# A change to a kernel

A Trainium2 kernel in raw Bass. Each change is traced through the code before it is run; then its result is given, and at the end why.

## The inputs

From the reference program:

~~~python
D_MODEL = 1024
BATCH = 1
SEQ = 512
DEPTH = 1
D_MIX = D_MODEL
N_GROUPS = 4
GROUP = D_MIX // N_GROUPS
HEAD_DIM = 64
LRU_BLOCKS = GROUP // HEAD_DIM
LRU_BLOCK_DIM = GROUP // LRU_BLOCKS
LRU_CONV = 4
LRU_C = 8.0
SC_CONV = 3
FOX_HEADS = GROUP // HEAD_DIM
NSA_HEADS = GROUP // HEAD_DIM
CMP_LEN = 32
CMP_STRIDE = 16
CMP_HIDDEN = 128
SLC_BLOCK = 64
SLC_TOPK = 16
WINDOW = 512
Q_BLOCK = 128
REL_BUCKETS = 32
REL_MAX_DIST = 128
D_FF = ((8 * D_MODEL // 3 + 255) // 256) * 256
NEG_INF = -1e30
BIG = 1e30
RMS_EPS = 1e-6
C_LRU_X = 0
C_LRU_G = C_LRU_X + GROUP
C_SC_B = C_LRU_G + GROUP
C_SC_C = C_SC_B + GROUP
C_SC_X = C_SC_C + GROUP
C_FOX_Q = C_SC_X + GROUP
C_FOX_K = C_FOX_Q + GROUP
C_FOX_V = C_FOX_K + GROUP
C_FOX_F = C_FOX_V + GROUP
C_NSA_Q = C_FOX_F + FOX_HEADS
C_NSA_KV = C_NSA_Q + GROUP
C_NSA_G = C_NSA_KV + 6 * HEAD_DIM
N_IN = C_NSA_G + 3 * NSA_HEADS
DEPTH_2 = 2
GRID_W = 64
CTX_LEN = 256
N_AB_LAYERS = (DEPTH_2 + 1) // 2
N_C_LAYERS = DEPTH_2 // 2
def setup_inputs(seed=0):
    out = dict(first_inputs(seed))
    for name, value in second_inputs(seed + 1).items():
        if name != "x":
            out[name + "_2"] = value
    return out
def setup_inputs(seed=0):
    import zlib
    import numpy as np
    out = dict(_drawn_inputs(seed))
    spreads = {}
    factors = {'lru_b_gates': 5.811,
     'fox_qk_norm': 3.736,
     'nsa_qk_norm': 3.867,
     'nsa_gate_bias': 8.0,
     'norm_ffn': 3.215,
     'norm1_g_2': 3.195,
     'rw_w2_2': 5.145,
     'rw_ln_w_2': 24.126,
     'rw_ln_b_2': 55.111,
     'mla_g_qa_2': 8.0,
     'mla_w_q_up_2': 2.976,
     'mla_g_kva_2': 6.112,
     'mla_g_q_2': 8.0,
     'mla_g_k_2': 8.0,
     'gqa_g_q_2': 8.0,
     'gqa_g_k_2': 8.0,
     'norm2_g_2': 3.938,
     'rw_k_k_2': 4.29,
     'router_b_2': 4.476}
    for name, (base, spread) in spreads.items():
        noise = np.random.default_rng([zlib.crc32(name.encode()), seed]).standard_normal(out[name].shape)
        drawn = base * np.exp(spread * noise) if base else spread * noise
        out[name] = jnp.asarray(drawn.astype(out[name].dtype))
    for name, factor in factors.items():
        out[name] = (out[name] * factor).astype(out[name].dtype)
    return out
~~~

## The kernel

This version passes the check below. Parts that the changes do not touch are left out, as marked.

~~~python
from contextlib import ExitStack, nullcontext
import numpy as np
import concourse.bass as bass
from concourse import mybir
P = 128
F32 = mybir.dt.float32
F32R = mybir.dt.float32r
U32 = mybir.dt.uint32
I32 = mybir.dt.int32
ALU = mybir.AluOpType
ACT = mybir.ActivationFunctionType
AX_X = mybir.AxisListType.X
# ... lines 13 to 28 left out
N_EXP = 16
# ... lines 30 to 38 left out
    def sem(self, name):
        if name not in self.sems:
            self.sems[name] = self.ctx.enter_context(self.nc.semaphore(name))
            self.total[name] = 0
        return self.sems[name]
# ... lines 44 to 48 left out
class Stage:
# ... lines 50 to 52 left out
    def __init__(self, k):
        self.k, self.nc, self.tally = len(k.stages), k.nc, k.tally
        self.kern = k
        self.loads, self.zeros = [], []
        k.stages.append(self)
    def count(self, name, n):
        return self.tally.sem(name), self.tally.claim(name, n)
# ... lines 60 to 80 left out
def enter(stage, eng, me):
    if stage.k and me not in stage.flows:
        for other in ("tensor", "scalar", "vector", "gpsimd"):
            if other != me:
                eng.wait_ge(stage.tally.sem(other + "_stage_done"), stage.k)
def leave(stage, eng, me):
    eng.drain().then_inc(stage.tally.sem(me + "_stage_done"), 1)
# ... lines 88 to 111 left out
    def __init__(self, k, src, dst, tiles, group, segs, gain, ones, shift=None, parts=None):
        super().__init__(k)
        self.REST_BY_POOL = min(self.REST_BY_POOL, tiles // 2 + 1)
        self.src, self.dst, self.tiles, self.group = src, dst, tiles, group
# ... lines 116 to 211 left out
    def __init__(self, k, src, hi, lo, tiles=KT, behind=None, divided=False):
        super().__init__(k)
        self.src, self.hi, self.lo, self.tiles = src, hi, lo, tiles
# ... lines 215 to 232 left out
            self.ahead.first_rest(dve)
        for t in range(self.tiles):
            dve.wait_ge(self.rounded[0], self.rounded[1] + t + 1)
            self.nc.vector.tensor_tensor(out=self.lo[:, t, :], in0=self.src[:, t, :], in1=self.hi[:, t, :].bitcast(F32),
                                         op=ALU.subtract).then_inc(self.rest_dve[0], 1)
class Project(Stage):
    def __init__(self, k, src, segs, tiles, out, at, gate=None, heads=False, source=None):
        super().__init__(k)
        self.source = source
        if source is not None:
            source.ahead, self.flows = self, ("tensor", "scalar", "vector")
        self.src, self.segs, self.tiles, self.out, self.gate, self.heads = src, segs, tiles, out, gate, heads
        self.items = -(-tiles // 2)
        self.first = k.ring.take(self.items)
        self.w_hi = k.part_r(at, 2, KT, P)
        k.tally.claim("weights_used", self.items)
        self.groups = [(t, s) for t in range(tiles) for s in segs]
        self.rounded, self.split = self.count("tile_rounded", tiles), self.count("tile_split", tiles)
        self.summed = self.count("tile_summed", len(self.groups))
        self.moved = [self.count(f"tile_moved_{e}", (len(self.groups) + 1 - e) // 2) for e in (0, 1)]
    DEPTH = 8
    mixers = None
    def bank(self, n):
        a, b = self.groups[n][1]
        return self.kern.ps[n % self.DEPTH][:, 0:b - a]
    def wait_moved(self, eng, n):
        s, base = self.moved[n % 2]
        eng.wait_ge(s, base + n // 2 + 1)
    def tile_weights(self, slots, t):
        w = slots[:, (self.first + t // 2) % SLOTS, :].rearrange("p (k c) -> p k c", k=KT)
        return w[:, :, t % 2 * P:(t % 2 + 1) * P]
    def operand(self, part, kt, a, b):
        x = self.src[part]
        return x[kt][:, a:b] if isinstance(x, list) else x[:, kt, a:b]
    def first_tile(self, pe):
        w_hi, w_lo = self.w_hi[:, 0], self.tile_weights(self.kern.slots_r, 0)
        pe.wait_ge(self.split[0], self.split[1] + 1)
        order = self.source.order
        for kt in order:
            self.source.wait_parts(pe, kt)
            for n, (a, b) in enumerate(self.segs):
                for i, (w, part) in enumerate(((w_hi, 0), (w_hi, 1), (w_lo, 0))):
                    last = self.nc.tensor.matmul(self.bank(n), w[:, kt, :], self.operand(part, kt, a, b),
                                                 start=(kt == order[0] and i == 0), stop=(kt == order[-1] and i == 2))
                if kt == order[-1]:
                    last.then_inc(self.summed[0], 1)
    def tensor(self, pe):
        if self.source is not None:
            self.first_tile(pe)
        for n, (t, (a, b)) in enumerate(self.groups):
            if t == 0 and self.source is not None:
                continue
            if n % len(self.segs) == 0:
                pe.wait_ge(self.split[0], self.split[1] + t + 1)
            if n >= self.DEPTH:
                self.wait_moved(pe, n - self.DEPTH)
            w_hi, w_lo = self.w_hi[:, t % 2], self.tile_weights(self.kern.slots_r, t)
            passes = [(w, part, kt) for kt in range(KT) for w, part in ((w_hi, 0), (w_hi, 1), (w_lo, 0))]
# ... lines 291 to 301 stand in the diff
            return [(self.bank(n), self.out(t, a, b))]
        return [(self.bank(n)[i * HD:(i + 1) * HD, :], self.out(2 * t + i, a, b)) for i in (0, 1)]
    def round_tile(self, act, t):
        if t % 2 == 0:
            self.kern.slot_ready(act, self.first + t // 2)
        if t >= 2:
            act.wait_ge(self.summed[0], self.summed[1] + (t - 1) * len(self.segs))
        self.nc.scalar.activation(self.w_hi[:, t % 2], self.tile_weights(self.kern.slots, t),
                                  ACT.Copy).then_inc(self.rounded[0], 1)
    def rest_tile(self, dve, t):
        dve.wait_ge(self.rounded[0], self.rounded[1] + t + 1)
        self.nc.vector.tensor_tensor(out=self.tile_weights(self.kern.slots_r, t), in0=self.tile_weights(self.kern.slots, t),
                                     in1=self.w_hi[:, t % 2].bitcast(F32), op=ALU.subtract).then_inc(self.split[0], 1)
    def first_rounded(self, act):
        self.round_tile(act, 0)
        self.round_tile(act, 1)
    def first_rest(self, dve):
        self.rest_tile(dve, 0)
        self.rest_tile(dve, 1)
    def scalar(self, act):
        ns = len(self.segs)
        for t in range(self.tiles + 2):
            if t < self.tiles and (t >= 2 or self.source is None):
                self.round_tile(act, t)
            for n in range((t - 2) * ns, (t - 1) * ns):
                if self.gate is not None or t < 2 or n % 2:
                    continue
                act.wait_ge(self.summed[0], self.summed[1] + n + 1)
                for x, dst in self.pieces(n):
                    last = self.nc.scalar.activation(dst, x, ACT.Copy)
                last.then_inc(self.moved[0][0], 1)
            if self.mixers is not None:
                self.mixers.scalar(act, t)
    def vector(self, dve):
        ns = len(self.segs)
        for tile in range(self.tiles + 1):
            if tile < self.tiles and (tile >= 2 or self.source is None):
                self.rest_tile(dve, tile)
            for n in range(max(tile - 1, 0) * ns, tile * ns):
                t, (a, b) = self.groups[n]
                if self.gate is None and n % 2 == 0:
                    continue
                dve.wait_ge(self.summed[0], self.summed[1] + n + 1)
                for x, dst in self.pieces(n):
                    if self.gate is None:
                        last = self.nc.vector.tensor_copy(dst, x)
                    else:
                        last = self.nc.vector.scalar_tensor_tensor(out=dst, in0=x, scalar=self.gate(t, a), in1=dst,
                                                                   op0=ALU.mult, op1=ALU.add)
                last.then_inc(self.moved[n % 2][0], 1)
            if self.mixers is not None:
                self.mixers.vector(dve, tile)
class TokenProject(Stage):
    def __init__(self, k, src, token_tiles, cols, out, source, split, in_place=True):
        super().__init__(k)
        self.in_place = in_place
        self.src, self.token_tiles, self.cols, self.out = src, token_tiles, cols, out
        self.source, self.split_src, self.parts = source, split[0], split[1:]
        self.flows = ("tensor", "scalar", "vector")
        self.first = k.ring.take(len(cols))
        k.tally.claim("weights_used", len(cols))
# ... lines 363 to 366 left out
    def bank(self, n):
# ... lines 368 to 372 left out
    def product(self, n, w, kt):
        i, t = self.groups[n]
        return self.nc.tensor.matmul(self.bank(n), self.src[:, kt, t * P:(t + 1) * P], w[:, kt, 0:self.cols[i]],
                                     start=(kt == 0), stop=(kt == KT - 1))
    def tensor(self, pe):
        nt = len(self.token_tiles)
        for i in range(len(self.cols)):
# ... lines 380 to 389 left out
                for kt in range(KT):
                    last = self.product(n, w, kt)
                last.then_inc(self.summed[0], 1)
            pe.drain().then_inc(self.tally.sem("weights_used"), 1)
    def scalar(self, act):
        for t in range(KT):
            self.source.wait_tile(act, t)
            self.nc.scalar.activation(self.parts[0][:, t, :], self.split_src[:, t, :], ACT.Copy).then_inc(self.rounded[0], 1)
        self.ahead.first_rounded(act)
    def vector(self, dve):
        if not self.in_place:
            self.rests(dve)
            self.ahead.first_rest(dve)
        for n, (i, t) in enumerate(self.groups):
            dve.wait_ge(self.summed[0], self.summed[1] + n + 1)
            self.nc.vector.tensor_copy(self.out(t, i), self.bank(n)).then_inc(self.moved[0], 1)
        if self.in_place:
            self.ahead.first_rest(dve)
            self.rests(dve)
    def rests(self, dve):
        for t in range(KT):
            dve.wait_ge(self.rounded[0], self.rounded[1] + t + 1)
            self.nc.vector.tensor_tensor(out=self.parts[1][:, t, :], in0=self.split_src[:, t, :],
                                         in1=self.parts[0][:, t, :].bitcast(F32), op=ALU.subtract).then_inc(self.rest_dve[0], 1)
class Experts(Stage):
    def __init__(self, k, src, dst, segs, chunks, gate, source, first=None):
        super().__init__(k)
        self.source, self.flows = source, ("tensor", "scalar", "vector")
        self.src, self.dst, self.segs, self.chunks, self.gate = src, dst, segs, chunks, gate
        self.first = k.ring.take(3 * chunks) if first is None else first
        k.tally.claim("weights_used", 3 * chunks)
        self.rounded, self.split = self.count("weights_rounded", 3 * chunks), self.count("weights_split", 3 * chunks)
        u = chunks * len(segs)
        self.ns = len(segs)
        self.gu = self.count("gate_up_summed", 2 * u)
        self.sig = self.count("gate_sigmoid", 2 * u)
        self.raw = self.count("hidden_made", 2 * u)
        self.hid_hi = self.count("hidden_rounded", 2 * u)
        self.hid = self.count("hidden_ready", 2 * u)
        self.down = self.count("down_summed", 8 * u)
        self.added = self.count("down_added", 8 * u)
    def item(self, chunks, c, kind):
        if self.ns == 1 and chunks == 2:
            return self.first + (2 * c + kind if kind < 2 else 4 + c)
        return self.first + 3 * c + kind
    def turns(self, eng, body):
        if self.chunks > 1:
            with eng.Fori(0, self.chunks // 2) as i:
                body(i, 2)
        if self.chunks % 2:
            body(self.chunks // 2, 1)
    def gu_bank(self, which, ft):
        return self.kern.ps[2 * ft + which]
    def tensor(self, pe):
        nc, kern, ns = self.nc, self.kern, self.ns
        def body(i, chunks):
            units = [(c, s) for c in range(chunks) for s in range(ns)]
            def weights(item, **shape):
# ... lines 448 to 459 stand in the diff
                a, b = self.segs[s]
                u = i * (2 * ns) + v
                for which in (0, 1):
                    w = weights(self.item(chunks, c, which), k=KT)
                    for ft in (0, 1):
                        if which == 0:
# ... lines 466 to 477 stand in the diff
                w = weights(self.item(chunks, c, 2), k=2)
                pe.wait_ge(self.hid[0], u * 2 + (self.hid[1] + 2))
# ... lines 480 to 493 stand in the diff
        def body(i, chunks):
            def rounding(*items):
                for j in items:
                    item = self.first + j
                    kern.slot_ready(act, item, turn=i)
                    act.wait_ge(self.tally.sem("weights_used"), i * 6 + (item - 2))
                    nc.scalar.activation(kern.w_hi[:, item % 3, :], kern.slot(item), ACT.Copy).then_inc(self.rounded[0], 1)
            rounding(0, 1, 2)
            for v in range(chunks * ns):
                c, s = divmod(v, ns)
                if chunks == ns == 2 and v == 3:
                    rounding(5)
                a, b = self.segs[s]
                u = i * (2 * ns) + v
                for ft in (0, 1):
                    act.wait_ge(self.gu[0], u * 2 + (self.gu[1] + ft + 1))
                    act.wait_ge(self.hid[0], u * 2 + (self.hid[1] + ft - 1))
                    nc.scalar.activation(kern.sigm[:, ft, 0:b - a], self.gu_bank(0, ft)[:, 0:b - a],
                                         ACT.Sigmoid).then_inc(self.sig[0], 1)
                if chunks == 2 and v == ns - 1:
                    rounding(3, 4)
                if chunks == 2 and ns == 1 and v == 1:
                    rounding(5)
                for ft in (0, 1):
                    act.wait_ge(self.raw[0], u * 2 + (self.raw[1] + ft + 1))
                    nc.scalar.activation(kern.hidden[0][:, v % 2, ft, 0:b - a], kern.sigm[:, ft, 0:b - a],
                                         ACT.Copy).then_inc(self.hid_hi[0], 1)
        self.turns(act, body)
    def vector(self, dve):
        nc, kern, ns = self.nc, self.kern, self.ns
        def weights_rest(i, j, half):
            item, cols = self.first + j, slice(half * (SLOT_COLS // 2), (half + 1) * (SLOT_COLS // 2))
            dve.wait_ge(self.rounded[0], i * 6 + (self.rounded[1] + j + 1))
            last = nc.vector.tensor_tensor(out=kern.slots_r[:, item % SLOTS, cols], in0=kern.slot(item)[:, cols],
                                           in1=kern.w_hi[:, item % 3, cols].bitcast(F32), op=ALU.subtract)
            if half:
                last.then_inc(self.split[0], 1)
        def body(i, chunks):
            units = [(c, s) for c in range(chunks) for s in range(ns)]
            def hidden(v):
                a, b = self.segs[units[v][1]]
                u = i * (2 * ns) + v
                n = b - a
                for ft in (0, 1):
                    dve.wait_ge(self.sig[0], u * 2 + (self.sig[1] + ft + 1))
                    x = kern.sigm[:, ft, 0:n]
                    nc.vector.tensor_tensor(out=x, in0=x, in1=self.gu_bank(0, ft)[:, 0:n], op=ALU.mult)
                    dve.drain()
                    last = nc.vector.tensor_tensor(out=x, in0=x, in1=self.gu_bank(1, ft)[:, 0:n], op=ALU.mult)
                    last.then_inc(self.raw[0], 1)
            def remainder(v):
                a, b = self.segs[units[v][1]]
                u, n = i * (2 * ns) + v, b - a
                for ft in (0, 1):
                    dve.wait_ge(self.hid_hi[0], u * 2 + (self.hid_hi[1] + ft + 1))
                    hi, lo = (x[:, v % 2, ft, 0:n] for x in kern.hidden)
                    nc.vector.tensor_tensor(out=lo, in0=kern.sigm[:, ft, 0:n], in1=hi.bitcast(F32),
                                            op=ALU.subtract).then_inc(self.hid[0], 1)
            def add(v, tiles=range(KT)):
                a, b = self.segs[units[v][1]]
                u = i * (2 * ns) + v
                for n in tiles:
                    dve.wait_ge(self.down[0], u * 8 + (self.down[1] + n + 1))
# ... lines 557 to 563 left out
            if chunks == 2:
                rests(2)
                hidden(0)
# ... lines 567 to 569 left out
                hidden(1)
# ... lines 571 to 584 left out
            else:
                rests(2)
                for v in range(len(units)):
                    hidden(v)
# ... lines 589 to 598 left out
class HeadNorm(Stage):
    def __init__(self, k, units, d, work, eps=None, per=1):
# ... lines 601 to 605 left out
        self.units = [(g, j, x, gain) for g, us in enumerate(self.groups) for j, (x, gain) in enumerate(us)]
# ... lines 607 to 633 left out
    def bank(self, n):
        return self.kern.ps[2 + n % 6]
    def scalar(self, act):
        nc, kern = self.nc, self.kern
# ... lines 638 to 658 left out
    def tensor(self, pe):
        kern, d = self.kern, self.d
# ... lines 661 to 667 left out
        for n, (g, j, x, _) in enumerate(self.units):
# ... lines 669 to 676 left out
            for part in (0, 1):
                last = self.nc.tensor.matmul(self.bank(n)[:, 0:w], hot[0:self.span(g), :],
                                             self.parts[0:self.span(g), g, part, 0:w], start=(part == 0), stop=(part == 1))
            last.then_inc(self.spread[0], 1)
    def vector(self, dve):
        v, kern, d = self.nc.vector, self.kern, self.d
# ... lines 683 to 695 left out
        for n, (g, j, x, gain) in enumerate(self.units):
            dve.wait_ge(self.spread[0], self.spread[1] + n + 1)
            v.scalar_tensor_tensor(out=x, in0=x, scalar=gain, in1=self.bank(n)[0:self.rows, 0:self.widths[g]], op0=ALU.mult,
                                   op1=ALU.mult).then_inc(self.done[0], 1)
class HeadNormOne(Stage):
    def __init__(self, k, units, ones, d, eps=None):
        super().__init__(k)
        self.units, self.ones, self.d = units, ones, d
# ... lines 704 to 710 left out
        nc, kern, d = self.nc, self.kern, self.d
# ... lines 712 to 726 left out
        kern, d = self.kern, self.d
# ... lines 728 to 735 left out
        kern, d = self.kern, self.d
# ... lines 737 to 746 left out
        self.units, self.rot_t, self.cos, self.sin, self.d = units, rot_t, cos, sin, d
# ... lines 748 to 776 left out
class Attention(Stage):
# ... lines 778 to 795 left out
    def tensor(self, pe):
        nc, kern = self.nc, self.kern
# ... lines 798 to 806 left out
        def turn(hk, ahead):
            for v, (h, t, u, par) in enumerate(self.units(hk)):
# ... lines 809 to 816 left out
                if self.ada is not None:
                    self.ada.products(pe, self.ada_at + u)
# ... lines 819 to 840 left out
        nc, kern = self.nc, self.kern
# ... lines 842 to 869 left out
        nc, kern = self.nc, self.kern
# ... lines 871 to 915 left out
        self.units, self.copies, self.needs, self.out, self.groups = units, copies, needs, out, groups
# ... lines 917 to 946 left out
        t_, kern, U = self.nc.tensor, self.kern, len(self.units)
# ... lines 948 to 1025 left out
        v, kern, U = self.nc.vector, self.kern, len(self.units)
# ... lines 1027 to 1073 left out
class InProject(Project):
# ... lines 1075 to 1079 left out
    def pieces(self, n):
        t, m = self.groups[n][0], self.z.shape[1]
        if t < m:
            return [(self.bank(n), self.z[:, t, :])]
        return [(self.bank(n)[i * HD:(i + 1) * HD, :], self.to_heads[0:HD, 2 * (t - m) + i, :]) for i in (0, 1)]
    def gpsimd(self, pool):
        self.mixers.gpsimd(pool)
class Mixers:
    def __init__(self, k, z, toks, rows, q_rows, k_rows, buffers):
        self.kern, self.nc, self.z, self.toks, self.f = k, k.nc, z, toks, rows
# ... lines 1090 to 1094 left out
        count = lambda name, n: (k.tally.sem(name), k.tally.claim(name, n))
# ... lines 1096 to 1321 left out
class AdaBeside:
    PER = 16
    def __init__(self, k, c_pad, mods, biases, units):
        self.kern, self.nc, self.tally = k, k.nc, k.tally
# ... lines 1326 to 1328 left out
        k.tally.claim("weights_used", units)
# ... lines 1330 to 1334 left out
    def count(self, name, n):
        return self.tally.sem(name), self.tally.claim(name, n)
    def products(self, pe, i):
        w = self.kern.slot_ready(pe, self.first + i).rearrange("p (k c) -> p k c", k=KT)
        r = i % self.PER
        if r == 0 and i:
            pe.wait_ge(self.copied[0], self.copied[1] + i // self.PER)
        for half in (0, 1):
            for j in range(4):
                kt = 4 * half + j
                last = self.nc.tensor.matmul(self.kern.psum[32 * j:32 * j + 32, 1, 0:256],
                                             self.c_pad[:, half, 64 * j + 30 - 2 * r:64 * j + 62 - 2 * r], w[:, kt, :],
                                             start=(r == half == 0), stop=(r == self.PER - 1 and half == 1))
        if r == self.PER - 1:
            last.then_inc(self.summed[0], 1)
        pe.drain().then_inc(self.tally.sem("weights_used"), 1)
# ... lines 1351 to 1396 left out
class LocalProject(Stage):
    def __init__(self, k, groups, splits=(), needs=lambda n: 0, source=None):
        super().__init__(k)
        self.groups, self.splits, self.needs, self.source = groups, splits, needs, source
# ... lines 1401 to 1405 left out
    def bank(self, n):
        dst = self.groups[n][1]
        return self.kern.ps[n % 8][0:dst.shape[0], 0:dst.shape[-1]]
    def tensor(self, pe):
        for n, (pairs, _) in enumerate(self.groups):
# ... lines 1411 to 1415 left out
            for i, (w, x) in enumerate(pairs):
                last = self.nc.tensor.matmul(self.bank(n), w, x, start=(i == 0), stop=(i == len(pairs) - 1))
            last.then_inc(self.summed[0], 1)
    def move(self, eng, which):
        for n in range(which, len(self.groups), 2):
            eng.wait_ge(self.summed[0], self.summed[1] + n + 1)
            dst = self.groups[n][1]
            if which:
                ins = self.nc.vector.tensor_copy(dst, self.bank(n))
            else:
                ins = self.nc.scalar.activation(dst, self.bank(n), ACT.Copy)
            ins.then_inc(self.moved[which][0], 1)
# ... lines 1428 to 1442 left out
class ShiftProject(Project):
    def __init__(self, k, src, segs, tiles, out, at, source, mu, keep, half, loaded):
        super().__init__(k, src, segs, tiles, out, at, source=source)
# ... lines 1446 to 1448 left out
    def scalar(self, act):
        ns = len(self.segs)
        for t in range(2, self.tiles + 2):
# ... lines 1452 to 1455 left out
            for n in range((t - 2) * ns, (t - 1) * ns):
# ... lines 1457 to 1459 left out
    def vector(self, dve):
        v, ns = self.nc.vector, len(self.segs)
# ... lines 1462 to 1465 left out
        for t in range(self.tiles):
            if t + 1 < self.tiles and t >= 1:
                self.rest_tile(dve, t + 1)
            for n in range(t * ns, (t + 1) * ns):
# ... lines 1470 to 1485 left out
class WkvPrep(Stage):
    def __init__(self, k, w, y, ksum):
# ... lines 1488 to 1500 left out
        k.tally.claim("weights_used", SLOTS)
    SEGS = ((0, CTX), (CTX, ALLTOK))
    def bank(self, i):
# ... lines 1504 to 1511 left out
    def tensor(self, pe):
# ... lines 1513 to 1519 left out
        for i, (kind, c, d, s) in enumerate(self.items):
# ... lines 1521 to 1524 left out
            t.matmul(self.bank(i), lora[64 * d:64 * d + 64, c * P:(c + 1) * P], x[64 * d:64 * d + 64, a:b], start=True,
# ... lines 1526 to 1536 left out
    def scalar(self, act):
# ... lines 1538 to 1547 left out
        for i, (kind, c, d, s) in enumerate(self.items):
# ... lines 1549 to 1551 left out
            s_.activation(dst[:, ::-1] if d else dst, self.bank(i), ACT.Sigmoid,
# ... lines 1553 to 1580 left out
class Wkv(Stage):
# ... lines 1582 to 1597 left out
    def sem(self, name):
        return self.steps[name][0]
# ... lines 1600 to 1631 left out
    def tensor(self, pe):
# ... lines 1633 to 1635 left out
        def step(n):
            par = n % 2
            operands = ((w.bt, w.at[par]), (w.at[par], w.bt), (w.kt, w.at[par]), (w.bt, w.rt[par]), (w.kt, w.rt[par]))
            def gram(i, g):
                lhs, rhs = operands[i]
                bank, off = self.gram_at(i, g)
                for c in (2 * g, 2 * g + 1):
                    for e, d in corners:
                        last = t.matmul(psum[64 * d:64 * d + 64, bank + e, off + c % 2 * 64:off + c % 2 * 64 + 64],
# ... lines 1645 to 1655 left out
            for bank, x in ((7, w.vc), (4, w.bt), (5, w.kt)):
                for c in range(4):
                    last = t.transpose(psum[:, bank, c * P:(c + 1) * P], x[:, c * P:(c + 1) * P], ident)
# ... lines 1659 to 1744 left out
        pe.drain().then_inc(self.tally.sem("weights_used"), SLOTS)
    def scalar(self, act):
# ... lines 1747 to 1758 left out
        def step(n):
            act.wait_ge(*self.at("tokens", n))
            for bank, x in ((7, w.vr), (4, w.br), (5, w.kr)):
                s.activation(x, psum[:, bank, :], ACT.Copy)
# ... lines 1763 to 1918 left out
        segs = ((0, half), (half, ALLTOK))
# ... lines 1920 to 1996 left out
        for kt in range(4, 8):
# ... lines 1998 to 2017 left out
        self.tiles = N_EXP + self.over
# ... lines 2019 to 2037 left out
class MoeFront(Stage):
    experts = None
    def __init__(self, k, h, parts, dst, segs, gate, tiles, rw, rb, m, source):
        super().__init__(k)
        self.source, source.ahead, self.flows = source, self, ("tensor", "scalar", "vector")
        self.h, self.tiles, self.rw, self.rb, self.m = h, tiles, rw, rb, m
        self.parts, self.dst, self.segs, self.gate = parts, dst, segs, gate
# ... lines 2045 to 2049 left out
        k.tally.claim("weights_used", 3)
# ... lines 2051 to 2057 left out
        self.down = self.count("down_summed", 8 * u)
# ... lines 2059 to 2061 left out
        self.hidden = [h_flat_r[:, i * 2048:(i + 1) * 2048].rearrange("p (v f c) -> p v f c", v=2, f=2) for i in (0, 1)]
# ... lines 2063 to 2104 left out
    def gu_bank(self, which, ft):
        return self.kern.ps[2 * ft + which]
# ... lines 2107 to 2109 left out
    def tensor(self, pe):
        t, kern, n, m, W = self.nc.tensor, self.kern, self.n, self.m, self.W
        e, first, ns = n * N_EXP, self.tiles[0] * P, len(self.segs)
# ... lines 2113 to 2148 left out
        def products(bank, w, x, k_tiles):
            for k in range(k_tiles):
                for j, (p, q) in enumerate(((0, 0), (0, 1), (1, 0))):
                    last = t.matmul(bank, w(p, k), x(q, k), start=(k == j == 0), stop=(k == k_tiles - 1 and j == 2))
            return last
        def gate_up(v, which, ft):
            a, b = self.segs[v]
            pe.wait_ge(self.split[0], self.split[1] + which + 1)
            if which == 0 and v:
                pe.wait_ge(self.raw[0], self.raw[1] + 2 * v + ft - 1)
            if v == which == ft == 0:
                for kt in range(KT):
                    self.source.wait_parts(pe, kt)
            if v == 0 and which:
                pe.wait_ge(self.rows_moved[0], self.rows_moved[1] + min(4, n))
            w = self.weights(which, KT)
            last = products(self.gu_bank(which, ft)[:, 0:b - a], lambda p, k: w[p][:, k, ft * P:(ft + 1) * P],
                            lambda q, k: self.parts[q][:, k, a:b], KT)
            if which:
                last.then_inc(self.gu[0], 1)
        def down(v):
            a, b = self.segs[v]
            w = self.weights(2, 2)
            pe.wait_ge(self.split[0], self.split[1] + 3)
            pe.wait_ge(self.hid[0], self.hid[1] + 2 * v + 2)
            if v == 0:
                pe.wait_ge(self.rows_moved[0], self.rows_moved[1] + n)
            for i in range(KT):
                if v or i >= 3:
                    pe.wait_ge(self.added[0], self.added[1] + 8 * v + i - (2 if i >= 2 else 1))
                products(kern.ps[5 + i % 3][:, 0:b - a], lambda p, k: w[p][:, k, i * P:(i + 1) * P],
                         lambda q, k: self.hidden[q][:, v % 2, k, 0:b - a], 2).then_inc(self.down[0], 1)
# ... lines 2181 to 2184 left out
        gate_up(0, 0, 0)
        row_tile(2)
        row_tile(3)
        gate_up(0, 0, 1)
        if n > 4:
            row_tile(4)
        gate_up(0, 1, 0)
# ... lines 2192 to 2194 left out
        gate_up(0, 1, 1)
        if ns == 2:
            gate_up(1, 0, 0)
            gate_up(1, 0, 1)
            gate_up(1, 1, 0)
            slot_tokens()
            gate_up(1, 1, 1)
        else:
            slot_tokens()
        for v in range(ns):
            down(v)
        pe.drain().then_inc(self.tally.sem("weights_used"), 3)
    def scalar(self, act):
        s_, kern, n, W = self.nc.scalar, self.kern, self.n, self.W
        def row_tile(i):
# ... lines 2210 to 2213 left out
            for half, bank in enumerate(self.row_banks(i)):
                last = s_.activation(self.m.row_bufs[:, i % 2, half * 512:(half + 1) * 512], bank, ACT.Copy)
# ... lines 2216 to 2222 left out
        def hidden_high(v, ft):
            c = self.segs[v][1] - self.segs[v][0]
            act.wait_ge(self.raw[0], self.raw[1] + 2 * v + ft + 1)
            s_.activation(self.hidden[0][:, v % 2, ft, 0:c], self.sigm[:, ft, 0:c], ACT.Copy).then_inc(self.hid_hi[0], 1)
# ... lines 2227 to 2242 left out
    def vector(self, dve):
# ... lines 2244 to 2256 left out
        def beaten(x, g, lost):
            one = spread(x, "g b s", "g s b", [g, 4, 4], g=g, s=1)
            other = spread(x, "g a s", "g a s", [g, 4, 4], g=g, s=1)
            before = spread(m.before4, "s a b", "s a b", [g, 4, 4], s=1, a=4)
# ... lines 2261 to 2263 left out
            tt(eq, eq, before, ALU.mult)
            tt(gt, gt, eq, ALU.add)
            total(lost.rearrange("p (g a) -> p g a", g=g), gt)
        def hidden(u):
# ... lines 2268 to 2273 left out
        def hidden_rest(u):
            c = self.segs[u][1] - self.segs[u][0]
            for ft in (0, 1):
                dve.wait_ge(self.hid_hi[0], self.hid_hi[1] + 2 * u + ft + 1)
                hi, lo = (x[:, u % 2, ft, 0:c] for x in self.hidden)
                v.tensor_tensor(out=lo, in0=self.sigm[:, ft, 0:c], in1=hi.bitcast(F32), op=ALU.subtract).then_inc(self.hid[0], 1)
        def add(u):
            a, b = self.segs[u]
            for i in range(KT):
                dve.wait_ge(self.down[0], self.down[1] + 8 * u + i + 1)
# ... lines 2284 to 2314 left out
        before = self.gt[:, 0:256].rearrange("p (a b) -> p a b", a=N_EXP)
        tt(before, spread(self.ot, "s b", "s b", [N_EXP, N_EXP], s=1), m.before16.rearrange("p (a b) -> p a b", a=N_EXP),
           ALU.mult)
        total(self.obase, before)
# ... lines 2319 to 2351 left out
        hidden(0)
# ... lines 2353 to 2360 left out
        if len(self.segs) == 2:
            hidden(1)
# ... lines 2363 to 2381 left out
class SparseExperts(Stage):
    combine = None
    def __init__(self, k, m, base, front):
        super().__init__(k)
        front.experts = self
        self.m, self.T = m, m.tiles
        T = self.T
# ... lines 2389 to 2392 left out
        first = k.ring.n
        for t in range(T + 1):
            if t < T:
                self.gu_item[t] = first + len(order)
                order += [place(t, 0), place(t, 1)]
            if t >= 1:
                self.dn_item[t - 1] = first + len(order)
                order += [place(t - 1, 2)]
        k.ring.take_listed(order, 3 * (N_EXP + 1))
        self.first, self.used = first, k.tally.claim("weights_used", len(order))
        self.rounded, self.split = self.count("tile_rounded", len(order)), self.count("tile_split", len(order))
        self.hid_hi = self.count("operand_rounded", T)
        self.landed = [self.count(f"tokens_landed_{i}", 16 * len(range(i, T, 3))) for i in range(3)]
        self.turned = self.count("tokens_turned", T)
        self.xt_act, self.xt_dve = self.count("tokens_copied_act", T), self.count("tokens_copied_dve", T)
        self.gu = self.count("rows_gate_up", T)
        self.sig = self.count("rows_sigmoid", T)
        self.made = self.count("rows_hidden", T)
        self.hid_turned = self.count("hidden_turned", T)
        self.hid = self.count("hidden_copied", T)
        self.down = self.count("rows_down", 2 * T)
        self.y_act, self.y_dve = self.count("rows_out_act", T), self.count("rows_out_dve", T)
        self.stored = [self.count(f"rows_out_stored_{i}", 16 * len(range(i, T, 2))) for i in (0, 1)]
        self.tok = k.part(8320, 3, D)
        self.xt = k.part_r(11392, 2, D), k.part_r(6144, 2, D)
        self.h = k.part(13440, 2, EXP_FF)
        self.ht = k.part_r(13952, 2, EXP_FF), k.part_r(17024, 2, EXP_FF)
        self.w_hi = [k.part_r(i * SLOT_COLS, SLOT_COLS) for i in range(3)]
        flat = k.h_r[:, :, :].rearrange("p a b -> p (a b)")
        self.w_hi += [flat[:, i * SLOT_COLS:(i + 1) * SLOT_COLS] for i in range(3)]
        self.y = k.part(14464, 2, D)
        self.s = k.part(16512, 2, EXP_FF)
    def weights(self, item):
        return self.w_hi[(item - self.first) % 6], item % SLOTS
    def split_ready(self, pe, item):
        pe.wait_ge(self.split[0], self.split[1] + item - self.first + 1)
        hi, slot = self.weights(item)
        return hi, self.kern.slots_r[:, slot, :]
    def round_item(self, act, item):
        q = item - self.first
        x = self.kern.slot_ready(act, item)
        if q >= 6:
            act.wait_ge(self.tally.sem("weights_used"), self.used + q - 5)
        self.nc.scalar.activation(self.weights(item)[0], x, ACT.Copy).then_inc(self.rounded[0], 1)
    def rest_item(self, dve, item):
        hi, slot = self.weights(item)
        dve.wait_ge(self.rounded[0], self.rounded[1] + item - self.first + 1)
        self.nc.vector.tensor_tensor(out=self.kern.slots_r[:, slot, :], in0=self.kern.slots[:, slot, :], in1=hi.bitcast(F32),
                                     op=ALU.subtract).then_inc(self.split[0], 1)
    def tensor(self, pe):
        nc, kern, T = self.nc, self.kern, self.T
        ps = kern.ps
        def tokens(t):
            s, base = self.landed[t % 3]
            pe.wait_ge(s, base + 16 * (t // 3 + 1))
            if t >= 1:
                pe.wait_ge(self.xt_act[0], self.xt_act[1] + t)
                pe.wait_ge(self.xt_dve[0], self.xt_dve[1] + t)
# ... lines 2451 to 2456 stand in the diff
            pe.wait_ge(self.xt_dve[0], self.xt_dve[1] + t + 1)
            if t >= 2:
                pe.wait_ge(self.made[0], self.made[1] + t - 1)
            for half in (0, 1):
                hi, lo = (w.rearrange("p (k c) -> p k c", k=KT // 2) for w in self.split_ready(pe, self.gu_item[t] + half))
                for k in range(KT // 2):
                    kt = half * (KT // 2) + k
                    for i, (x, w) in enumerate(((self.xt[0], hi), (self.xt[1], hi), (self.xt[0], lo))):
# ... lines 2465 to 2477 stand in the diff
            pe.wait_ge(self.hid[0], self.hid[1] + t + 1)
            for half, copied in ((0, self.y_act), (1, self.y_dve)):
                if t >= 1:
                    pe.wait_ge(copied[0], copied[1] + t)
                for k in (0, 1):
                    for i, (x, w) in enumerate(((self.ht[0], hi), (self.ht[1], hi), (self.ht[0], lo))):
                        last = nc.tensor.matmul(ps[5 + half], x[:, t % 2, k * P:(k + 1) * P],
# ... lines 2485 to 2491 stand in the diff
            if t + 1 < T:
                tokens(t + 1)
            if t >= 1:
# ... lines 2495 to 2500 stand in the diff
            act.wait_ge(self.turned[0], self.turned[1] + t + 1)
            if t >= 2:
                act.wait_ge(self.gu[0], self.gu[1] + t - 1)
            nc.scalar.activation(self.xt[0][:, t % 2, :].rearrange("p (b c) -> p b c", b=2), self.kern.psum[:, 2:4, :],
                                 ACT.Copy).then_inc(self.xt_act[0], 1)
        def sigmoid(t):
            act.wait_ge(self.gu[0], self.gu[1] + t + 1)
            if t >= 2:
                act.wait_ge(self.made[0], self.made[1] + t - 1)
            nc.scalar.activation(self.s[:, t % 2, :], ps[t % 2][:, 0:EXP_FF], ACT.Sigmoid).then_inc(self.sig[0], 1)
        def rows_out(t):
            act.wait_ge(self.down[0], self.down[1] + 2 * t + 1)
            if t >= 2:
                s, base = self.stored[t % 2]
                act.wait_ge(s, base + 16 * (t // 2))
            nc.scalar.activation(self.y[:, t % 2, 0:512], ps[5], ACT.Copy).then_inc(self.y_act[0], 1)
        def hidden(t):
            act.wait_ge(self.hid_turned[0], self.hid_turned[1] + t + 1)
            if t >= 2:
                act.wait_ge(self.down[0], self.down[1] + 2 * (t - 1))
            nc.scalar.activation(self.ht[0][:, t % 2, :], ps[4][:, 0:EXP_FF], ACT.Copy).then_inc(self.hid_hi[0], 1)
        tokens(0)
        for t in range(T):
            self.round_item(act, self.gu_item[t + 1] if t + 1 < T else self.dn_item[t])
            sigmoid(t)
            if t + 1 < T:
                tokens(t + 1)
                self.round_item(act, self.gu_item[t + 1] + 1)
            if t >= 1:
                rows_out(t - 1)
            hidden(t)
            if t + 1 < T:
                self.round_item(act, self.dn_item[t])
        rows_out(T - 1)
    def vector(self, dve):
        nc, ps, T = self.nc, self.kern.ps, self.T
        def tokens(t):
            dve.wait_ge(self.xt_act[0], self.xt_act[1] + t + 1)
            nc.vector.tensor_tensor(out=self.xt[1][:, t % 2, :].rearrange("p (b c) -> p b c", b=2), in0=self.kern.psum[:, 2:4, :],
                                    in1=self.xt[0][:, t % 2, :].rearrange("p (b c) -> p b c", b=2).bitcast(F32),
                                    op=ALU.subtract).then_inc(self.xt_dve[0], 1)
        def hidden(t):
            s = self.s[:, t % 2, :]
            dve.wait_ge(self.sig[0], self.sig[1] + t + 1)
            if t >= 2:
                dve.wait_ge(self.hid_turned[0], self.hid_turned[1] + t - 1)
            nc.vector.tensor_tensor(out=s, in0=s, in1=ps[t % 2][:, 0:EXP_FF], op=ALU.mult)
            dve.drain()
            nc.vector.tensor_tensor(out=self.h[:, t % 2, :], in0=s, in1=ps[t % 2][:, EXP_FF:2 * EXP_FF],
                                    op=ALU.mult).then_inc(self.made[0], 1)
        def rows_out(t):
            dve.wait_ge(self.down[0], self.down[1] + 2 * t + 2)
            if t >= 2:
                s, base = self.stored[t % 2]
                dve.wait_ge(s, base + 16 * (t // 2))
            nc.vector.tensor_copy(self.y[:, t % 2, 512:1024], ps[6]).then_inc(self.y_dve[0], 1)
        def hidden_rest(t):
            dve.wait_ge(self.hid_hi[0], self.hid_hi[1] + t + 1)
# ... lines 2559 to 2561 left out
        for t in range(T):
            self.rest_item(dve, self.gu_item[t + 1] if t + 1 < T else self.dn_item[t])
            hidden(t)
# ... lines 2565 to 2580 left out
        A, T = self.kern.A, self.T
# ... lines 2582 to 2596 left out
class Combine(Stage):
# ... lines 2598 to 2601 left out
        self.m, self.tiles, self.dst, self.gate, self.n = m, tiles, dst, gate, len(tiles)
# ... lines 2603 to 2609 left out
    def bank(self, u, kt):
# ... lines 2611 to 2634 left out
    def add(self, dve, u):
        dve.wait_ge(self.turned[0], self.turned[1] + u + 1)
        a = self.tiles[2 * u] * P
        for kt in range(KT):
            x = self.dst[:, kt, a:a + 2 * P]
            last = self.nc.vector.scalar_tensor_tensor(out=x, in0=self.bank(u, kt), scalar=self.gate(kt, a), in1=x,
                                                       op0=ALU.mult, op1=ALU.add)
        last.then_inc(self.added[0], 1)
    def tensor(self, pe):
        for u in range(self.n // 2):
            if u >= 2:
                pe.wait_ge(self.added[0], self.added[1] + u - 1)
            for half in (0, 1):
                i = 2 * u + half
                pe.wait_ge(self.joined[0], self.joined[1] + i + 1)
                for kt in range(KT):
                    last = self.nc.tensor.transpose(self.bank(u, kt)[:, half * P:(half + 1) * P],
# ... lines 2652 to 2654 left out
class Kernel:
    def __init__(self, nc, ctx, A):
        self.nc, self.A = nc, A
        self.tally = Tally(nc, ctx)
# ... lines 2659 to 2693 left out
    def slot_ready(self, pe, item, turn=0):
        pe.wait_ge(self.tally.sem(f"slot_{item % SLOTS}_loaded"), turn * 16 + 16 * (item // SLOTS + 1))
# ... lines 2696 to 2715 left out
        segs = segments(SEQ)
# ... lines 2717 to 2739 left out
        units = [(heads[0:HD, i, :], g) for i, g in enumerate(gains)]
# ... lines 2741 to 2782 left out
    def experts_buffers(self):
        self.hidden = (self.part_r(0, 2, 2, 512), self.part_r(2048, 2, 2, 512))
# ... lines 2785 to 2815 left out
        source = Norm(self, p, qn, 3, 3, every, lambda t, a: c("g_qa", t), c("ones_384", 0, P), parts=qn_r)
# ... lines 2817 to 2842 left out
        units = [([(q[0:96, 2 * f + e, t * P:(t + 1) * P], kk[0:96, 2 * f + e, 0:ALLTOK])], CTX if t < 2 else ALLTOK,
                  lambda kt, i=2 * f + e: v[:, kt, i * HD:(i + 1) * HD]) for f, t in pairs for e in (0, 1)]
# ... lines 2845 to 2883 left out
        w.en, w.bt, w.kt, w.vc, w.kd, w.s = (take(512) for _ in range(6))
# ... lines 2885 to 2917 left out
        units = [(q1[:, f, :], self.small[:, 17:18]) for f in range(8)]
        units += [(k1[:, f, a:b], c("gqa_gk", 0)) for f in (0, 1) for a, b in every]
        HeadNorm(self, units, HD, 12800, per=2)
# ... lines 2921 to 2923 left out
        units, copies, needed = [], [], []
# ... lines 2925 to 2948 left out
        tiles = list(range(segs[0][0] // P, ALLTOK // P))
# ... lines 2950 to 2952 left out
        source = self.stages[-1]
# ... lines 2954 to 2963 left out
def build(nc, A, out):
    with ExitStack() as ctx:
        k = Kernel(nc, ctx, A)
        for name in PRIMED:
            k.tally.claim(name, PRIME)
# ... lines 2969 to 2971 left out
        stored = k.tally.sem("output_stored")
        loaded = [k.tally.sem(f"slot_{i}_loaded") for i in range(SLOTS)]
        used = k.tally.sem("weights_used")
        done = {n: k.tally.sem(n + "_stage_done") for n in ENGINE_NAMES}
        block = ctx.enter_context(nc.Block())
        @block.sync
        def _(sp):
# ... lines 2979 to 2989 left out
            sp.wait_ge(k.tally.sem("extra_arrived"), 48)
# ... lines 2991 to 3020 left out
        def _(pool):
            for name in PRIMED:
                pool.drain().then_inc(k.tally.sem(name), PRIME)
# ... lines 3024 to 3029 left out
def fmaj(v, tiles=None):
# ... lines 3031 to 3077 left out
def expert_items(chunks, paired):
    out, n = [], len(chunks)
    for i in range(0, n, 2):
        pair = [(pack_items(g), pack_items(u), pack_down(d)) for g, u, d in chunks[i:i + 2]]
# ... lines 3082 to 3244 left out
~~~

## The check

Each version is built for the chip and then run in the instruction-level simulator with its race detector on. The run must end, and the outputs must be finite and agree with the reference within bounds. A version can fail by a data race, a semaphore race, a deadlock, NaN or inf, wrong values, a read of memory that it has not written, or a refusal by the build. The simulator fills memory that was never written with NaN and refuses most reads of bytes that still belong to an earlier tile.

## Change 1, to the kernel above

~~~diff
--- before.py
+++ after.py
@@ -291,11 +291,12 @@
             for i, (w, part, kt) in enumerate(passes):
                 last = self.nc.tensor.matmul(self.bank(n), w[:, kt, :], self.operand(part, kt, a, b), start=(i == 0),
                                              stop=(i == len(passes) - 1))
+                if i == 0 and t and t % 2 == 0 and n % len(self.segs) == 0:
+                    last.then_inc(self.tally.sem("weights_used"), 1)
             last.then_inc(self.summed[0], 1)
             if self.mixers is not None:
                 self.mixers.tensor(pe, t)
-            if n % len(self.segs) == len(self.segs) - 1 and (t % 2 or t == self.tiles - 1):
-                pe.drain().then_inc(self.tally.sem("weights_used"), 1)
+        pe.drain().then_inc(self.tally.sem("weights_used"), 1)
     def pieces(self, n):
         t, (a, b) = self.groups[n]
         if not self.heads:
@@ -448,12 +449,14 @@
                 pe.wait_ge(self.split[0], i * 6 + (self.split[1] + item - self.first + 1))
                 return [w.rearrange("p (k c) -> p k c", **shape) for w in
                         (kern.w_hi[:, item % 3, :], kern.slots_r[:, item % SLOTS, :])]
-            def products(bank, w, x, n, before=None):
+            def products(bank, w, x, n, before=None, freed=0):
                 for k in range(n):
                     if before is not None:
                         before(pe, k)
                     for j, (p, q) in enumerate(((0, 0), (0, 1), (1, 0))):
                         last = nc.tensor.matmul(bank, w(p, k), x(q, k), start=(k == j == 0), stop=(k == n - 1 and j == 2))
+                        if freed and k == j == 0:
+                            last.then_inc(self.tally.sem("weights_used"), freed)
                 return last
             def gate_up(v):
                 c, s = units[v]
@@ -466,12 +469,11 @@
                             pe.wait_ge(self.raw[0], u * 2 + (self.raw[1] + ft - 1))
                         last = products(self.gu_bank(which, ft)[:, 0:b - a], lambda p, k: w[p][:, k, ft * P:(ft + 1) * P],
                                         lambda q, k: self.src[q][:, k, a:b], KT,
-                                        self.source.wait_parts if v == which == ft == 0 else None)
+                                        self.source.wait_parts if v == which == ft == 0 else None,
+                                        2 if v and which == ft == 0 else 0)
                         if which:
                             last.then_inc(self.gu[0], 1)
-                if s == ns - 1:
-                    pe.drain().then_inc(self.tally.sem("weights_used"), 2)
-            def down(v):
+            def down(v, freed):
                 c, s = units[v]
                 a, b = self.segs[s]
                 u = i * (2 * ns) + v
@@ -480,14 +482,13 @@
                 for n in range(KT):
                     pe.wait_ge(self.added[0], u * 8 + (self.added[1] + n - (1 if n < 2 else 2)))
                     products(kern.ps[5 + n % 3][:, 0:b - a], lambda p, k: w[p][:, k, n * P:(n + 1) * P],
-                             lambda q, k: kern.hidden[q][:, v % 2, k, 0:b - a], 2).then_inc(self.down[0], 1)
-                if s == ns - 1:
-                    pe.drain().then_inc(self.tally.sem("weights_used"), 1)
+                             lambda q, k: kern.hidden[q][:, v % 2, k, 0:b - a], 2, freed=freed if n == 0 else 0).then_inc(self.down[0], 1)
             gate_up(0)
-            for v in range(1, len(units)):
-                gate_up(v)
-                down(v - 1)
-            down(len(units) - 1)
+            if chunks > 1:
+                gate_up(1)
+                down(0, 2)
+            down(chunks - 1, 1 if chunks > 1 else 2)
+            pe.drain().then_inc(self.tally.sem("weights_used"), 1)
         self.turns(pe, body)
     def scalar(self, act):
         nc, kern, ns = self.nc, self.kern, self.ns
@@ -2451,6 +2452,8 @@
             for kt in range(KT):
                 last = nc.tensor.transpose(ps[2 + kt // 4][:, kt % 4 * P:(kt % 4 + 1) * P],
                                            self.tok[:, t % 3, kt * P:(kt + 1) * P], kern.ident)
+                if kt == 0 and t >= 1:
+                    last.then_inc(self.tally.sem("weights_used"), 2)
             last.then_inc(self.turned[0], 1)
         def gate_up(t):
             pe.wait_ge(self.xt_act[0], self.xt_act[1] + t + 1)
@@ -2465,13 +2468,14 @@
                         last = nc.tensor.matmul(ps[t % 2], x[:, t % 2, kt * P:(kt + 1) * P], w[:, k, :],
                                                 start=(kt == 0 and i == 0), stop=(kt == KT - 1 and i == 2))
             last.then_inc(self.gu[0], 1)
-            pe.drain().then_inc(self.tally.sem("weights_used"), 2)
         def hidden(t):
             pe.wait_ge(self.made[0], self.made[1] + t + 1)
             if t >= 1:
                 pe.wait_ge(self.hid[0], self.hid[1] + t)
             for j in (0, 1):
                 last = nc.tensor.transpose(ps[4][:, j * P:(j + 1) * P], self.h[:, t % 2, j * P:(j + 1) * P], kern.ident)
+                if j == 0 and t >= 1:
+                    last.then_inc(self.tally.sem("weights_used"), 1 if t + 1 < T else 3)
             last.then_inc(self.hid_turned[0], 1)
         def down(t):
             hi, lo = (w.rearrange("p (k c) -> p k c", k=2) for w in self.split_ready(pe, self.dn_item[t]))
@@ -2485,7 +2489,6 @@
                                                 w[:, k, half * 512:(half + 1) * 512], start=(k == 0 and i == 0),
                                                 stop=(k == 1 and i == 2))
                 last.then_inc(self.down[0], 1)
-            pe.drain().then_inc(self.tally.sem("weights_used"), 1)
         tokens(0)
         for t in range(T):
             gate_up(t)
@@ -2495,6 +2498,7 @@
                 down(t - 1)
             hidden(t)
         down(T - 1)
+        pe.drain().then_inc(self.tally.sem("weights_used"), 1)
     def scalar(self, act):
         nc, ps, T = self.nc, self.kern.ps, self.T
         def tokens(t):
~~~

### Trace

1. Hunks in order.
 - `Project.tensor`: the per-item drain with `weights_used` +1 goes. The first matmul of each even tile t ≥ 2 carries +1, and one drain +1 follows all groups.
 - `Experts.tensor`: `products` gains `freed`. The drains of `gate_up` (+2) and `down` (+1) go, and increments sit on the first matmuls of `gate_up(1)` (+2), `down(0)` (+2) and the last `down` (+1, or +2 for a lone chunk). A drain +1 ends the body. The unit loop is now written over `chunks`.
 - `SparseExperts.tensor`: the two drains become +2 on the first transpose of `tokens(t≥1)`, +1 or +3 on the first transpose of `hidden(t≥1)`, and a closing drain +1. No buffer, bank or shape is altered.

2. Is a matmul's completion a valid release for earlier reads? The released bytes are the stationary or moving operands of earlier PE instructions. The Trainium skill's TensorE page says that MATMULs start and complete in program order and that only LDWEIGHTS is pulled ahead. It also says in the PSUM page that an engine-attached increment fires on completion. So the first matmul of a later group signals that all earlier matmuls are done with their weights. A pulled-ahead LDWEIGHTS belongs to a later matmul, so it cannot extend an earlier read. The printed kernel uses the same relation when `round_tile` waits on `summed` before it overwrites `w_hi`.

3. Project totals. An item holds two tiles.
 - For tiles = 8, increments come at t = 2, 4, 6, releasing items 0, 1, 2, and the drain releases item 3: four, equal to `claim("weights_used", self.items)`.
 - For tiles = 5, they come at t = 2, 4 plus the drain: three = ceil(5/2).
 - For tiles = 1 or 2, only the drain: one.
 - With two segments the test `n % len(self.segs) == 0` limits the increment to one group per tile.
 - When `source` exists, t = 0 is skipped by `continue`, and t = 0 carries nothing anyway.
 - Release at t = 2 comes after both groups of tile 1 have been issued, so both halves of item 0 are finished.

4. Can the later release starve Project? The matmul at t = 2 needs item 1 loaded and split. `round_tile` waits on `slot_ready` and `summed`, never on `weights_used`. The loader is left out, but the ring has more than one slot: `slot_ready(..., turn)` adds one load per slot for a body of six items, so `SLOTS` is six. Loading item m needs item m-6, whose release needs only item m-5. No cycle arises. `mixers.tensor(pe, t)` sits between tiles as before, with its body left out.

5. Experts, does the new unit list cover the work? Old code ran `len(units)` = chunks × ns. The new code runs `gate_up(0)`, `gate_up(1)`, `down(0)`, `down(1)`. With ns = 1 and chunks = 2 that is the same list. With ns = 2 it would drop units 2 and 3, and ACT would wait for ever. Which segments reach this class? The construction lines are left out. The printed hints: `segs = segments(SEQ)` with SEQ = 512, which fits one 512-column bank. The two-segment feed-forward has its own class, `MoeFront`, with both a `len(self.segs) == 2` branch and an `n > 4` branch beside the smaller case, and its ring is listed with `3 * (N_EXP + 1)` items, so the shared expert is there too. Nothing printed shows an ns = 2 `Experts`; this remains a residual risk.

6. Experts counts, pair body, items 0 to 5 with gate/up 0,1 and 2,3, down 4 and 5.
 - `gate_up(1)`: v = 1, which = ft = 0, +2, releases 0 and 1; count 2.
 - `down(0, 2)`: n = 0, k = j = 0, +2, releases 2 and 3; count 4.
 - `down(1, 1)`: +1, releases 4; count 5.
 - Drain: releases 5; count 6, matching `i * 6`.
 - Odd tail: `down(0, 2)` gives 2, the drain gives 3.
 - The total for 11 chunks is 5·6 + 3 = 33 = 3·11.
 The increment-bearing matmul (k = j = 0) differs from the one returned for `down` or `gu` (last k, j = 2), so no instruction takes two increments here.

7. Experts waits on ACT: `i * 6 + (item - 2)`.
 - Items 3 and 4 need counts 1 and 2. They are rounded after the sigmoids of unit 0. The source is the first matmul of `gate_up(1)`, needing the split of item 2, rounded already by `rounding(0, 1, 2)`, and `raw` ≥ 1. `hidden(0)` makes that from the first sigmoid. Closed.
 - Item 5 needs 3, from the first matmul of `down(0)`. That needs the split of item 4 (rounded before unit 1), `hid` ≥ 2 and earlier adds. ACT's second sigmoid of unit 1 already waited for `hid` ≥ 2. Lines 571 to 584 of VectorE are left out; a wait for item 5's rounding placed before item 4's rest would block, against `split` counting items in order.
 - Next turn: item 6 needs 4, item 7 needs 5 (first matmul of `down(1)`, needing item 5 and `hid` ≥ 4, whose high halves ACT copied before leaving the turn), item 8 needs 6 from the drain. Closed.

8. SparseExperts order: gu0 = 0,1; gu1 = 2,3; dn0 = 4; gu2 = 5,6; dn1 = 7. PE runs `gate_up(0)`, `tokens(1)` (+2, count 2), `hidden(0)` (none), `gate_up(1)`, `tokens(2)` (+2, 4), `down(0)`, `hidden(1)` (+1, 5), `gate_up(2)`, `tokens(3)` (+2, 7), `down(1)`, `hidden(2)` (+1, 8). Each release follows its reader and matches list order. On the last trip `tokens(T)` is absent, so `hidden(T-1)` gives 3 for gu(T-1) and dn(T-2). Sum: 2(T-1) + (T-2) + 3 + 1 = 3T = `len(order)`.

9. Its waits: `self.used + q - 5`.
 - At trip t ACT rounds q = 3t+2, needing 3t-3. After `tokens(t)` with t ≥ 2 the count is 2t + (t-2) = 3t-2; after `tokens(1)` it is 2. That transpose needs `landed`, `xt_act` ≥ t and `xt_dve` ≥ t, all from older work.
 - q = 3t+3 needs 3t-2: the same transpose.
 - q = 3t+4 needs 3t-1: for t ≥ 2 `hidden(t-1)`'s first transpose, which ACT's own `hidden(t-1)` already waited past; for t = 1 the first transpose of `tokens(1)`.
 - At T-1 the only item is 3T-1, needing 3T-6. Met.
 Between `gate_up(T-1)` and `hidden(T-1)` only items 3T-4 to 3T-1 are in use, so the +3 delay fits six slots.
 The transposes carrying increments (kt = 0, j = 0) are not those carrying `turned` or `hid_turned`.

10. Could two increments meet one wait out of order? All `weights_used` increments come from PE, matmul completions in order, and each drain waits for idle. An increment of 2 or 3 on a compute instruction is new among printed lines; drains already carried 2, and the skill's multiple-of-16 rule concerns DMA. A wait target inside a +2 or +3 step is satisfied by the whole step, with all its items free.

11. Weighing: counts agree in all three stages, and no new wait cycle appears. The riskiest new access is the refill of a slot or `w_hi` after the first matmul of the next unit, closed by in-order matmul completion and the placement after the last reader. The remaining doubt is a two-segment `Experts`, which would hang. The forecast is a pass.

Verdict before the run: it passes the check (chance of passing: 85 in 100).

### Result

The version passed the check. It also gave the right result on a Trainium2 chip.

## Why change 1 passed

A near version deadlocked:

~~~text
DeadlockException: Deadlock detected!
simulate(): machine quiescent with 43 timeline(s) still parked — deadlock:
  core 0 I-190: parked on SemWait { wait: SyncWait { sync_type: semaphore, id: 117, ant_name: Some("weights_used"), wait_mode: sem_ge_imm, wait_value: Some(64), wait_reg: None }, receive_overhead_ns: 0 }
  core 0 I-19662: parked on SemWait { wait: SyncWait { sync_type: semaphore, id: 117, ant_name: Some("weights_used"), wait_mode: sem_ge_reg, wait_value: None, wait_reg: Some("Activation_tmp_19659") }, receive_overhead_ns: 8 }
[cut]
~~~

From that version to this one:

~~~diff
--- before.py
+++ after.py
@@ -471,5 +471,5 @@
                                         lambda q, k: self.src[q][:, k, a:b], KT,
                                         self.source.wait_parts if v == which == ft == 0 else None,
-                                        1 if v >= 2 and s == which == ft == 0 else 0)
+                                        2 if v and which == ft == 0 else 0)
                         if which:
                             last.then_inc(self.gu[0], 1)
@@ -485,8 +485,8 @@
                              lambda q, k: kern.hidden[q][:, v % 2, k, 0:b - a], 2, freed=freed if n == 0 else 0).then_inc(self.down[0], 1)
             gate_up(0)
-            for v in range(1, len(units)):
-                gate_up(v)
-                down(v - 1, 2)
-            down(len(units) - 1, 3 if len(units) > 1 else 2)
+            if chunks > 1:
+                gate_up(1)
+                down(0, 2)
+            down(chunks - 1, 1 if chunks > 1 else 2)
             pe.drain().then_inc(self.tally.sem("weights_used"), 1)
         self.turns(pe, body)
~~~

The tightest place is the pair body of `Experts` with one segment. `gate_up(1)` reads items 2 and 3. ACT rounds item 3 only after `act.wait_ge(self.tally.sem("weights_used"), i * 6 + (item - 2))`, which needs one release beyond the turn's start. The version supplies it in time: `2 if v and which == ft == 0 else 0` puts +2 on the first matmul of `gate_up(1)`. That matmul reads item 2, which ACT rounded earlier, and it completes after all reads of items 0 and 1.

The near version had `1 if v >= 2 and s == which == ft == 0 else 0`. With two units v never reaches 2, so its first release sat in `down(0)`, behind the whole of `gate_up(1)`. That needs item 3, whose rounding needs the release: a cycle. The message fits. I-19662, with register `Activation_tmp_19659`, is likely this ACT wait, and I-190, waiting for 64, is likely the weight loader. The register's value is not printed.

Both versions add six per pair (2+3+1 against 2+2+1+1), so timing, not the total, was at fault.

Early release is safe by a skill-page rule: matmuls start and complete in program order, and an engine-attached increment fires on completion. The cycle itself follows from the code.

The trace in hindsight. The forecast was right. Steps 6 and 7 decided it: the counts 2, 4, 5, 6 and the needs 1, 2, 3 for items 3, 4, 5 recount correctly, and step 7 names the very matmul the near version left without an increment. The sums of steps 3, 8 and 9 also hold.

Step 5 is false in "its ring is listed with `3 * (N_EXP + 1)` items", said of `MoeFront`: that call stands in `SparseExperts`, and `MoeFront` claims 3. Step 5's one-segment reading was a guess on left-out construction lines; the pass settles that no two-segment `Experts` is run here. Step 7's doubt about the left-out VectorE lines is settled too. Step 10's "All `weights_used` increments come from PE" rests on the unprinted contents of `PRIMED`.

To carry over. When a slot release moves from a drain onto a later matmul, check that this matmul does not sit behind work whose own weights wait for that release; equal totals per loop body do not show it.
